# A change to a kernel

A Trainium2 kernel in Tile. Each change is traced through the code before it is run; then its result is given, and at the end why.

## The inputs

From the reference program:

~~~python
D_MODEL = 1024
BATCH = 1
SEQ = 512
DEPTH = 2
N_A_LAYERS = DEPTH // 2
N_B_LAYERS = DEPTH - N_A_LAYERS
D_FF = 4 * D_MODEL
NORM_EPS = 1e-6
NEG = -1e30
DIFF_HEAD_DIM = 64
DIFF_HEADS = D_MODEL // (2 * DIFF_HEAD_DIM)
Q_BLOCK = 128
REL_BUCKETS = 32
REL_MAX_DIST = 128
REL_HEADS = 2 * DIFF_HEADS
NSA_HEAD_DIM = 64
NSA_HEADS = D_MODEL // NSA_HEAD_DIM
NSA_KV_HEADS = 4
NSA_GROUP = NSA_HEADS // NSA_KV_HEADS
CMP_LEN = 32
CMP_STRIDE = 16
CMP_HIDDEN = 256
SLC_LEN = 64
SLC_TOPK = 16
SLC_FORCED_LOCAL = 2
FORCE_BONUS = 1e4
WINDOW = 512
NSA_Q_BLOCK = 32
NSA_IN_COLS = NSA_HEADS * NSA_HEAD_DIM + 3 * NSA_HEADS
KV_COLS = 6 * NSA_KV_HEADS * NSA_HEAD_DIM
N_A = DEPTH // 2
N_B = DEPTH - N_A
PLE_DIM = 256
EPS = 1e-6
ROPE_THETA = 10000.0
A_HEADS = 4
A_DQK = 128
A_DV = 256
A_QK = A_HEADS * A_DQK
A_VW = A_HEADS * A_DV
A_CONV = 4
A_CHUNK = 64
A_COLS = 2 * A_QK + 3 * A_VW + 2 * A_HEADS
B_KV_HEADS = 4
B_HD = 128
DILATED_GROUPS = ((128, 1), (512, 4), (2048, 16))
def setup_inputs(seed=0):
    out = dict(first_inputs(seed))
    for name, value in second_inputs(seed + 1).items():
        if name != "x":
            out[name + "_2"] = value
    return out
def setup_inputs(seed=0):
    import zlib
    import numpy as np
    out = dict(_drawn_inputs(seed))
    spreads = {}
    factors = {'attn_norm': 5.327,
     'mlp_norm': 2.79,
     'a_subln': 6.844,
     'kv_ada_b': 6.995,
     'kv_norm': 8.0,
     'cmp_pos': 4.37,
     'final_norm': 2.691,
     'norm_kv_2': 4.522,
     'knorm_2': 8.0,
     'norm_b_2': 4.578,
     'qnorm_b_2': 8.0,
     'ple_norm_2': 5.075}
    for name, (base, spread) in spreads.items():
        noise = np.random.default_rng([zlib.crc32(name.encode()), seed]).standard_normal(out[name].shape)
        drawn = base * np.exp(spread * noise) if base else spread * noise
        out[name] = __import__('jax').numpy.asarray(drawn.astype(out[name].dtype))
    for name, factor in factors.items():
        out[name] = (out[name] * factor).astype(out[name].dtype)
    return out
~~~

## The kernel

This version passes the check below. Parts that the changes do not touch are left out, as marked.

~~~python
import math
from contextlib import ExitStack
import concourse.bass as bass
import concourse.tile as tile
from concourse import mybir
from concourse._compat import with_exitstack
import concourse._compat as _compat
def _warn_once_fixed(msg, *args, **kwargs):
    kwargs.pop("level", None)
    pass
_compat.warn_once_per_call_stack = _warn_once_fixed
_compat.log.warn_once_per_call_stack = _warn_once_fixed
# ... lines 13 to 17 left out
FT = mybir.dt.float32
FR = mybir.dt.float32r
AF = mybir.ActivationFunctionType
OP = mybir.AluOpType
AX = mybir.AxisListType
PS = bass.MemoryType.PSUM
D = 1024
T = 512
NEG = -1e30
# ... lines 27 to 33 left out
def net_kernel(ctx, tc, A, out, dbg=None):
# ... lines 35 to 39 left out
    def ctile(p, shape, name, dt=FT, tag=None, bufs=None):
        return p.tile(shape, dt, name=name, tag=tag or name, bufs=bufs)
    cst = ctx.enter_context(tc.tile_pool(name="cst", bufs=1))
    xpool = ctx.enter_context(tc.tile_pool(name="xpool", bufs=1))
    wpool = ctx.enter_context(tc.tile_pool(name="wpool", bufs=5))
    work = ctx.enter_context(tc.tile_pool(name="work", bufs=10))
    tiny = ctx.enter_context(tc.tile_pool(name="tiny", bufs=24))
    psum = ctx.enter_context(tc.tile_pool(name="psum", bufs=1, space=PS))
    dram = ctx.enter_context(tc.tile_pool(name="dram", bufs=1, space=bass.MemoryType.DRAM))
    def wk():
        return work.tile([128, 512], FT, name="wk", tag="wk", bufs=10)
    def tn(n=1):
        return tiny.tile([128, n], FT, name="tn", tag="tn%d" % n, bufs=24 if n == 1 else 4)
# ... lines 53 to 55 left out
    def pt(tag):
        ring = RING[tag]
        i = turn.get(tag, 0)
        turn[tag] = i + 1
        t = ring[i % len(ring)]
        return psum.tile([128, 512], FT, name=tag, tag=t, bufs=PB[t])
    def rings(**kw):
        RING.update({k: v.split() for k, v in kw.items()})
    def dump(name, ap_sb, dst):
        nc.sync.dma_start(dst, ap_sb)
    act.preload_act_table_set("natural_log_exp_and_others")
    stc = ctile(cst, [8, 128], "stc")
    nc.sync.dma_start(stc, A["c"].rearrange("o (a b) -> (o a) b", b=128))
    ident = ctile(cst, [128, 128], "ident")
    nc.sync.dma_start(ident, A["k_ident"])
    onesR = ctile(cst, [128, 128], "onesR", FR)
    ones_ = wk()[:, :128]
    pool.memset(ones_, 1.0)
    dve.tensor_copy(onesR, ones_)
    ones = onesR.bitcast(FT)
    eps = ctile(cst, [128, 1], "eps")
    dve.memset(eps, EPS)
    one1 = ctile(cst, [128, 1], "one1")
    dve.memset(one1, 1.0)
    stA, stB, stC = wk()[:, :128], wk()[:, :128], wk()[:, :128]
    for s in (stA, stC):
        pool.memset(s, 0.0)
    at = {}
    def flat(a):
        names = "abcdef"[:len(a.shape)]
        return a if len(a.shape) == 1 else a.rearrange("%s -> (%s)" % (" ".join(names), " ".join(names)))
    def put(eng, s, i, r, nme):
        n = int(flat(A[nme]).shape[0]) // 128
        eng.dma_start(s[r:r + n], flat(A[nme]).rearrange("(a b) -> a b", b=128))
        at[nme] = (i, r)
        return r + n
    def put_first():
        put(nc.sync, stB, 1, 112, "attn_norm")
        put(nc.sync, stB, 1, 0, "ada_b")
        put(nc.sync, stB, 1, 96, "kv_ada_b")
    r = 0
    for nme in ["mlp_norm", "kv_norm", "final_norm", "norm_a_2", "norm_kv_2", "norm_b_2", "ple_norm_2", "hnorm_a_2"]:
        r = put(pool, stA, 0, r, nme)
    r = 0
    for nme in ["conv_a_2", "knorm_2", "qnorm_b_2", "a_subln"]:
        r = put(pool, stC, 2, r, nme)
    vec = ctile(cst, [128, 3, 128], "vec")
    def vec_T(i, s):
        p = pt("tp")
        pe.transpose(p[:, :128], s, ident)
        dve.tensor_copy(vec[:, i, :], p[:, :128])
    def V(nme, i=0, n=8):
        a, b = at[nme]
        return vec[:, a, b + i * n:b + i * n + n]
    cact = ctile(cst, [128, 8], "cact")
    rep32 = ctile(cst, [128, 128], "rep32")
    pool.dma_start(rep32, A["k_rep32"])
    ce = tn(8)
    p = pt("tp")
    pe.transpose(p[:, :8], stc, ident[:8, :8])
    cv_ = tn(8)
    dve.tensor_copy(cv_, p[:, :8])
    dve.tensor_scalar(ce, cv_, -80.0, None, op0=OP.max)
    act.activation(ce, ce, AF.Exp, scale=-1.0)
    dve.tensor_scalar(ce, ce, 1.0, None, op0=OP.add)
    dve.reciprocal(ce, ce)
    dve.tensor_mul(cact, cv_, ce)
    raws = {"n": 0}
    def raw_tile():
        return wpool.tile([128, 2048], FT, name="raw", tag="raw", bufs=2)
    class Stream:
# ... lines 127 to 129 left out
        def add(self, nk, ncols, mode, dmas):
            self.src.append((nk, ncols, mode, dmas))
        def prep_next(self):
            nk, ncols, mode, dmas = self.src[self.nprep]
            self.nprep += 1
            raw = raw_tile()
            rv = raw[:, :nk * ncols].rearrange("p (k c) -> p k c", k=nk)
            if mode == "zero":
                pool.memset(raw[:, :nk * ncols], 0.0)
            for dst, s in dmas:
                nc.sync.dma_start(dst(rv), s)
            if mode == "col":
                parts = [(0, nk, 0, ncols // 2), (0, nk, ncols // 2, ncols)]
            elif mode == "k":
                parts = [(0, nk // 2, 0, ncols), (nk // 2, nk, 0, ncols)]
            else:
                parts = [(0, nk, 0, ncols)]
            for k0, k1, c0, c1 in parts:
                n = (k1 - k0) * (c1 - c0)
                h = wpool.tile([128, 1024], FR, name="wh", tag="wh", bufs=5)
                l = wpool.tile([128, 1024], FR, name="wl", tag="wl", bufs=5)
                hv = h[:, :n].rearrange("p (k c) -> p k c", k=k1 - k0)
                lv = l[:, :n].rearrange("p (k c) -> p k c", k=k1 - k0)
                src = rv[:, k0:k1, c0:c1]
                act.activation(hv, src, AF.Copy)
                dve.tensor_sub(lv, src, hv.bitcast(FT))
                self.ready.append((hv, lv))
        def prefetch(self):
            while len(self.ready) < self.cur + self.LA and self.nprep < len(self.src):
                self.prep_next()
        def get(self, n):
            while len(self.ready) < min(self.cur + n, 10 ** 9):
                self.prep_next()
            got = self.ready[self.cur:self.cur + n]
            self.cur += n
            return got
    W = Stream()
    def wsrc(w, nk=8):
        return w.rearrange("(k p) c -> p k c", p=128)
    def add_block(w, c0, ncols=256, mode="col", nk=8, k0=0):
# ... lines 170 to 236 left out
    def mm3(ps, quads, start=True, stop=True):
# ... lines 238 to 243 left out
    def ftile(w, hH, hL, t0, t1, evac, nk=8):
        wh, wl = w
        ps = pt("mm")
# ... lines 247 to 249 left out
        ps = pt("mm")
# ... lines 251 to 257 left out
    def out_proj(hH, hL, evac, evac_last, na=6, nb=2):
# ... lines 259 to 264 left out
        for a, b in ((0, 256), (256, 512)):
            for ct in range(8):
                wh, wl = ws[ct // 4]
                c0 = (ct % 4) * 128
# ... lines 269 to 271 left out
    hH = ctile(cst, [128, 8, 512], "hH", FR)
    hL = ctile(cst, [128, 8, 512], "hL", FR)
    X = {}
# ... lines 275 to 278 left out
    class Norm:
        def __init__(self):
            self.acc = work.tile([128, 512], FT, name="accn", tag="accn", bufs=2)
            self.got = [False, False]
            self.R = None
        def add(self, ct, t0, t1):
            src = X["t"][:, ct, t0:t1]
            i = 0 if t0 == 0 else 1
            if not self.got[i]:
                act.activation(self.acc[:, t0:t1], src, AF.Square)
                self.got[i] = True
                if t1 == T:
                    self.got[1] = True
            else:
                sq = wk()
                act.activation(sq[:, :t1 - t0], src, AF.Square)
                dve.tensor_add(self.acc[:, t0:t1], self.acc[:, t0:t1], sq[:, :t1 - t0])
        def fin(self, t0, t1):
            self.R = self.acc
            ps = pt("s")
            n = t1 - t0
            pe.matmul(ps[:, :n], ones, self.acc[:, t0:t1], start=True, stop=True)
            rsq(self.R[:, t0:t1], ps[:, :n], 1.0 / D)
        def apply(self, G, sh, t0, t1, dH=None, dL=None):
            for c in range(8):
                t = wk()[:, :t1 - t0]
                dve.scalar_tensor_tensor(t, X["t"][:, c, t0:t1], G[:, c:c + 1], self.R[:, t0:t1],
                                         op0=OP.mult, op1=OP.mult)
                H, L = hH[:, c, t0:t1], hL[:, c, t0:t1]
                if sh is None:
                    split(H, L, t)
                else:
                    act.activation(H, t, AF.Identity, bias=sh[:, c:c + 1])
                    dve.scalar_tensor_tensor(L, t, sh[:, c:c + 1], H.bitcast(FT), op0=OP.add, op1=OP.subtract)
    def rsq(dst, src, scale):
        act.activation(dst, src, AF.Ln, scale=scale, bias=eps)
        act.activation(dst, dst, AF.Exp, scale=-0.5)
    def sigm(dst, src, keep=None):
        v = dst if keep is None else keep
        dve.tensor_scalar(v, src, -80.0, None, op0=OP.max)
        act.activation(dst, v, AF.Exp, scale=-1.0)
        act.activation(dst, dst, AF.Ln, bias=one1)
        act.activation(dst, dst, AF.Exp, scale=-1.0)
    mod = ctile(cst, [128, 112], "mod")
    def ada_src(chunk):
        if chunk < 12:
            return A["ada_w"][chunk // 6], (chunk % 6) * 1024
        return A["kv_ada_w"], (chunk - 12) * 1024
    def ada_load(st, chunk, j, kh):
        w, c0 = ada_src(chunk)
        c0 += j * 512
        raw = st.tile([128, 2048], FT, name="ar", tag="ar", bufs={"st0": 5, "st1": 1}.get(st.name, 2))
        rv = raw.rearrange("p (k c) -> p k c", k=4)
        nc.sync.dma_start(rv, wsrc(w)[:, kh * 4:kh * 4 + 4, c0:c0 + 512])
        return rv
    def ada_mac(acc, rv, k, kk):
        if kk == 0:
# ... lines 336 to 356 stand in the diff
        acc, tr = wk(), wk()
        if j == 0:
            part[chunk] = tn(32)
        for kh in range(2):
            rv = ada_load(st, chunk, j, kh)
            for k in range(4):
                ada_mac(acc, rv, k, kh * 4 + k)
        dve.transpose(out=tr, in_=acc)
        dve.tensor_reduce(part[chunk][:, 16 * j:16 * j + 16], tr.rearrange("p (b r) -> p b r", r=32), AX.X, OP.add)
        if j == 1:
            ps = pt("tp")
            pe.matmul(ps[:, :32], rep32, part[chunk], start=True, stop=True)
            for m in range(4):
                r = slice(32 * m, 32 * m + 32)
                dve.tensor_add(mod[r, chunk * 8:chunk * 8 + 8], ps[r, m:32:4], vec[r, 1, chunk * 8:chunk * 8 + 8])
# ... lines 372 to 374 left out
        def some(self, st, n=1):
            while n and self.left:
                ada(st, self.left.pop(0))
                n -= 1
    def M(chunk):
        return mod[:, chunk * 8:chunk * 8 + 8]
    def gain(nme, i, chunk):
        g = ctile(cst, [128, 8], "g_%s%d" % (nme, i))
        dve.scalar_tensor_tensor(g, M(chunk), 1.0, V(nme, i), op0=OP.add, op1=OP.mult)
        return g
    x = x_new()
    bias_r = dram.tile([16, 384], FT, name="bias_r", tag="bias_r")
# ... lines 387 to 397 stand in the diff
            for hf in range(2):
                ps = pt("tp")
                for i in range(4):
                    c0 = (hf * 4 + i) * 128
# ... lines 402 to 420 stand in the diff
                                        ap=[[0, 128], [64, 4], [1, 64]]))
        lsc = wk()[:, :128].rearrange("p (a d) -> p a d", a=2)
        lv = lamb.rearrange("p (a b) d -> p a b d", b=2)
        dve.tensor_mul(lsc, lv[:, :, 0, :], lv[:, :, 1, :])
        ls = tn(2)
        dve.tensor_reduce(ls, lsc, AX.X, OP.add)
        act.activation(ls, ls, AF.Exp)
        dve.tensor_sub(nlam, ls[:, 1:2], ls[:, 0:1])
        dve.tensor_scalar(nlam, nlam, lam_init, None, op0=OP.subtract)
    def bias_build():
        rb = wk()[:32, :16]
        nc.sync.dma_start(rb, A["rel_bias"])
        oh = wk()[:32, :256]
        nc.sync.dma_start(oh, A["k_onehot"])
        anti = wk()[:128, :128]
        nc.sync.dma_start(anti, A["k_anti"])
        brow = wk()[:16, :384]
        dve.memset(brow[:, 256:384], NEG)
        ps = pt("s")
        pe.matmul(ps[:16, :256], rb, oh, start=True, stop=True)
        dve.tensor_copy(brow[:, 0:256], ps[:16, :256])
        nc.sync.dma_start(bias_r, brow)
        for i in range(8):
            tz = wk()
            nc.sync.dma_start(tz.rearrange("p (a b) -> p a b", a=2), bass.AP(tensor=bias_r.tensor, offset=bias_r.offset + 2 * i * 384,
                                       ap=[[1, 128], [384, 2], [1, 256]]))
            ps = pt("s")
            pe.matmul(ps, anti, tz, start=True, stop=True)
            t = wk()
            act.activation(t, ps, AF.Copy)
            nc.sync.dma_start(bias_d[:, 2 * i:2 * i + 2, :].rearrange("p a b -> p (a b)"), t)
    def bias_tile(st, col, dst):
        pool.memset(dst[:, 0:256], 0.0)
        nc.sync.dma_start(dst[:, 256:512], bias_d[:, col, :])
    def x_back():
        x = x_new()
        for hf in range(2):
            nc.sync.dma_start(x[:, :, hf * 256:hf * 256 + 256], xs[:, :, hf * 256:hf * 256 + 256])
    def scaled(e, f0, f1=None, eng=None):
        if eng is act:
            if f1 is not None:
                dve.tensor_mul(f0, f0, f1)
            act.activation(e, e, AF.Copy, scale=f0)
        else:
            (eng or pool).tensor_scalar(e, e, f0, f1, op0=OP.mult, **({} if f1 is None else {"op1": OP.mult}))
        return e
    def pair_T(st, pr, probs):
        n = (3, 7)[pr]
        H = st.tile([128, n, 128], FR, name="aH%d" % pr, tag="aH%d" % pr, bufs=2 - pr)
        L = st.tile([128, n, 128], FR, name="aL%d" % pr, tag="aL%d" % pr, bufs=2 - pr)
# ... lines 471 to 476 left out
        for bank in banks:
            ps = pt("tp")
            for i, (e, kb) in enumerate(bank):
                pe.transpose(ps[:, i * 128:i * 128 + 128], e[:, kb * 128:kb * 128 + 128], ident)
            m = len(bank)
            split(H[:, i0:i0 + m, :], L[:, i0:i0 + m, :], ps[:, :m * 128].rearrange("p (b c) -> p b c", c=128))
            i0 += m
        out = []
        for kb in range(2 * pr + 2):
            i = 2 * kb
            j = min(i + 2, n)
            out.append((kb, (2 * pr + 2 - (j - i)) * 128, H[:, i:j, :].rearrange("p b c -> p (b c)"),
                        L[:, i:j, :].rearrange("p b c -> p (b c)")))
        return out
    def pv3(o, pr, movs, vH, vL, stop=True):
        seq = []
        for kb, c0, H, L in movs:
            d = o[:, c0:2 * pr * 128 + 256]
            seq += [(d, vH(kb), H), (d, vH(kb), L), (d, vL(kb), H)]
        for i, (d, s_, m_) in enumerate(seq):
            pe.matmul(d, s_, m_, start=i == 0, stop=i == len(seq) - 1)
    def at_tiles(st, bufs=1):
        return (st.tile([128, 13, 128], FR, name="atH", tag="atH", bufs=bufs),
                st.tile([128, 13, 128], FR, name="atL", tag="atL", bufs=bufs))
    def at_mov(t, kb):
        return t[:, 4 * kb:3 * kb + 4, :].rearrange("p b c -> p (b c)")
    def softmax_exp(s_ps, bias, w):
        sb = wk()[:, :w]
        nm, sm = tn(), tn()
        dve.tensor_tensor_reduce(out=sb, in0=s_ps, in1=bias, scale=-1.0, scalar=3e38, op0=OP.add, op1=OP.min,
                                 accum_out=nm)
        act.activation(sb, sb, AF.Exp, scale=-1.0, bias=nm, accum_out=sm)
        return sb, sm
    class Pipe:
        def __init__(self, lag, order):
            self.q, self.lag, self.order = [], lag, order
        def put(self, *parts):
            self.q.append([0, None, parts])
            self.step()
# ... lines 516 to 529 left out
    def resid(gt, nrm=None):
        def ev(ct, ps, t0, t1):
# ... lines 532 to 534 left out
            else:
                dve.scalar_tensor_tensor(xv, ps, gt[:, ct:ct + 1], xv, op0=OP.mult, op1=OP.add)
            if nrm is not None:
                nrm.add(ct, t0, t1)
        return ev
    def ple(st, l, pw):
        pin = ctile(st, [128, 4, 256], "pin")
        nc.sync.dma_start(pin, A["p_2"].rearrange("l o (tb t) d -> t (l o) tb d", t=128)[:, l])
        pH = ctile(st, [128, 2, 512], "pH", FR)
        pL = ctile(st, [128, 2, 512], "pL", FR)
        for k in range(2):
            ps = pt("tp")
            for tb in range(4):
                pe.transpose(ps[:, tb * 128:tb * 128 + 128], pin[:, tb, k * 128:k * 128 + 128], ident)
            split(pH[:, k, :], pL[:, k, :], ps)
        for ch in range(2):
            (wh, wl), = W.get(1)
            W.prefetch()
            for j in range(4):
                c0 = j * 128
                ps = pt("mm")
# ... lines 556 to 559 left out
                else:
                    mm3(ps, [(pH[:, k, c0:c0 + 128], pL[:, k, c0:c0 + 128], wh[:, k, :], wl[:, k, :])
                             for k in range(2)])
                    act.activation(pw[:, j, ch * 512:ch * 512 + 512], ps, AF.Copy)
    with tc.tile_pool(name="st1", bufs=1) as st:
        vsc = ctile(st, [128, 1], "vsc")
        dve.tensor_scalar(vsc, V("a_subln", 0, 1), 1.0 - lam_init, None, op0=OP.mult)
        def stack2(ps, t0, dst, scale, m, both):
            pass
        def qkv(hp):
            R = {}
            wq = W.get(2)
            for i in range(2):
                W.prefetch()
                h = 2 * hp + i
                qs = st.tile([128, 2, 512], FR, name="qs", tag="qs", bufs=2)
                def ev(ps, t0, t1, qs=qs):
                    for m in range(2):
                        a, b = (m * 64, m * 64 + 64), ((1 - m) * 64, (1 - m) * 64 + 64)
                        act.activation(qs[a[0]:a[1], m, :], ps[a[0]:a[1], :], AF.Copy, scale=0.125)
                        dve.scalar_tensor_tensor(qs[b[0]:b[1], m, :], ps[a[0]:a[1], :], 0.125,
                                                 qs[a[0]:a[1], m, :].bitcast(FT), op0=OP.mult, op1=OP.subtract)
                ftile(wq[i], hH, hL, 0, T, ev)
                R["q", h] = qs
            wkk = W.get(2)
            for i in range(2):
                W.prefetch()
# ... lines 587 to 589 left out
                def ev(ps, t0, t1, kh=kh, kl=kl):
                    for m in range(2):
                        a, b = (m * 64, m * 64 + 64), ((1 - m) * 64, (1 - m) * 64 + 64)
                        act.activation(kh[a[0]:a[1], m, :], ps[a[0]:a[1], :], AF.Copy)
                        act.activation(kh[b[0]:b[1], m, :], ps[a[0]:a[1], :], AF.Copy)
                        for d in (a, b):
                            dve.tensor_sub(kl[d[0]:d[1], m, :], ps[a[0]:a[1], :], kh[a[0]:a[1], m, :].bitcast(FT))
                ftile(wkk[i], hH, hL, 0, T, ev)
                R["k", h] = (kh, kl)
            wv = W.get(2)
            W.prefetch()
            vh = st.tile([128, 4, 256], FR, name="vh", tag="vh", bufs=2)
            vl = st.tile([128, 4, 256], FR, name="vl", tag="vl", bufs=2)
            for tb in range(4):
                vtile(wv, hH, hL, tb, lambda ps, tb: split(vh[:, tb, :], vl[:, tb, :], ps))
            R["v"] = (vh, vl)
            return R
        def attn(h, R, direct):
            qs = R["q", h]
            kh, kl = R["k", h]
            vh, vl = R["v"]
            e0 = (h % 2) * 128
            bt = st.tile([128, 2, 512], FT, name="bt", tag="bt", bufs=2)
            for m in range(2):
                bias_tile(st, 2 * h + m, bt[:, m, :])
            box = {}
            def front(pr):
                got = []
                for qb in (2 * pr, 2 * pr + 1):
                    w = 128 * qb + 128
                    q0 = qb * 128
                    ee = []
                    for m in range(2):
                        s = pt("s")
                        pe.matmul(s[:, :w], qs[:, m, q0:q0 + 128], kh[:, m, :w], start=True, stop=False)
                        pe.matmul(s[:, :w], qs[:, m, q0:q0 + 128], kl[:, m, :w], start=False, stop=True)
                        ee.append(softmax_exp(s[:, :w], bt[:, m, 512 - w:], w))
                    got.append(ee)
                return got
            def norm(got):
                probs = []
                for ee in got:
                    r0, r1 = tn(), tn()
                    dve.reciprocal(r1, ee[1][1])
                    dve.scalar_tensor_tensor(r1, r1, nlam, ee[0][1], op0=OP.mult, op1=OP.mult)
                    dve.reciprocal(r0, ee[0][1])
                    a = ee[1][0]
                    dve.scalar_tensor_tensor(a, a, r1, ee[0][0], op0=OP.mult, op1=OP.add)
                    probs.append(scaled(a, r0, eng=SE_A))
                return probs
            def back(pr, movs):
                if pr == 0:
                    box["o"] = pt("o")
# ... lines 643 to 647 left out
                act.activation(sq, o, AF.Square)
                ss = pt("s")
                pe.matmul(ss, ones, sq, start=True, stop=True)
                Rr = wk()
                rsq(Rr, ss, 1.0 / 128)
                dst = wk() if direct else y[:, h, :]
                dve.scalar_tensor_tensor(dst, o, vsc, Rr, op0=OP.mult, op1=OP.mult)
                if direct:
                    split(hH[:, h, :], hL[:, h, :], dst)
            for pr in range(2):
                pipe.put(lambda pr=pr: front(pr), norm, lambda p, pr=pr: pair_T(st, pr, p), lambda m, pr=pr: back(pr, m))
        later = Ada([2, 4, 3])
        bias_build()
        cur = qkv(0)
        lam()
        nc.sync.dma_start(xs, x)
        y = x_new()
        pipe = Pipe(*PIPE_A)
        for hp in range(4):
            W.prefetch()
            attn(2 * hp, cur, hp == 3)
            attn(2 * hp + 1, cur, hp == 3)
            if hp in (2, 3):
                pipe.flush()
            if hp < 3:
# ... lines 673 to 678 left out
        nrm = Norm()
        out_proj(hH, hL, resid(M(2)), resid(M(2), nrm))
    def check(name):
        if dbg is not None and name in dbg:
# ... lines 683 to 685 left out
    def mlp(l, nrm, nxt, g, sh, gt, later):
        halves(lambda a, b: (nrm.fin(a, b), nrm.apply(g, sh, a, b)))
        with tc.tile_pool(name="mlp%d" % l, bufs=1) as st:
# ... lines 689 to 699 left out
            def w1(n, half=False):
                if half:
                    ws = W.get(n)
                    for a, b in ((0, 256), (256, 512)):
                        for i, w in enumerate(ws):
                            ftile(w, hH, hL, a, b, lambda ps, t0, t1, i=i: ev1(n1["n"] + i, ps, t0, t1))
                        W.prefetch()
                    n1["n"] += n
                    return
                for _ in range(n):
                    w, = W.get(1)
                    W.prefetch()
                    ftile(w, hH, hL, 0, T, lambda ps, t0, t1, i=n1["n"]: ev1(i, ps, t0, t1))
# ... lines 713 to 756 left out
    with tc.tile_pool(name="st2", bufs=1) as st:
# ... lines 758 to 762 left out
        with tc.tile_pool(name="st2a", bufs=1) as s2:
# ... lines 764 to 886 left out
        with tc.tile_pool(name="st2b", bufs=1) as s2:
# ... lines 888 to 891 left out
            def qproj(g):
                R = {}
                ws = W.get(2)
                for i in range(2):
                    W.prefetch()
                    for rr in range(2):
                        R[2 * i + rr] = s2.tile([128, 2, 512], FR, name="qs", tag="qs", bufs=4)
                    def ev(ps, t0, t1, i=i):
                        for rr in range(2):
# ... lines 901 to 903 left out
                            act.activation(q[a[0]:a[1], hi, :], ps[a[0]:a[1], :], AF.Copy, scale=0.125)
                            act.activation(q[b[0]:b[1], 1 - hi, :], ps[a[0]:a[1], :], AF.Copy, scale=0.125)
                            dve.scalar_tensor_tensor(q[b[0]:b[1], hi, :], ps[a[0]:a[1], :], 0.125,
                                                     q[a[0]:a[1], hi, :].bitcast(FT), op0=OP.mult, op1=OP.subtract)
                            dve.scalar_tensor_tensor(q[a[0]:a[1], 1 - hi, :], ps[a[0]:a[1], :], 0.125,
                                                     q[a[0]:a[1], hi, :].bitcast(FT), op0=OP.mult, op1=OP.subtract)
                    ftile(ws[i], hH, hL, 0, T, ev)
                return R
            def cmp_probs(g, R):
                s = pt("s")
                for qb in range(4):
                    for rr in range(4):
                        c0 = qb * 128 + rr * 32
                        for i in range(2):
                            pe.matmul(s[:, c0:c0 + 32], R[rr][:, i, qb * 128:qb * 128 + 128], KcA[:, g, :],
                                      start=i == 0, stop=i == 1)
                sb = wk()
                for qb in range(4):
                    cs = slice(qb * 128, qb * 128 + 128)
                    dve.tensor_add(sb[:, cs].rearrange("p (r n) -> p r n", r=4),
                                   s[:, cs].rearrange("p (r n) -> p r n", r=4),
                                   cmask[:, qb, :].unsqueeze(1).to_broadcast([128, 4, 32]))
                v3 = sb.rearrange("p (a n) -> p a n", n=32)
                mx = tn(16)
# ... lines 928 to 930 left out
                sm = tn(16)
                dve.tensor_reduce(sm, v3, AX.X, OP.add)
# ... lines 933 to 936 left out
                dve.tensor_mul(v3, v3, sm.unsqueeze(2).to_broadcast([128, 16, 32]))
                pT = pt("tp")
                for qb in range(4):
                    pe.transpose(pT[:, qb * 128:qb * 128 + 128], sb[:, qb * 128:qb * 128 + 128], ident)
                pcH = s2.tile([128, 512], FR, name="pcH", tag="pcH", bufs=1)
                pcL = s2.tile([128, 512], FR, name="pcL", tag="pcL", bufs=1)
                split(pcH, pcL, pT)
                return pcH, pcL
            def attn(g, rr, R, pc, direct):
                h = 4 * g + rr
                q = R[rr]
                bt = s2.tile([128, 512], FT, name="bt", tag="bt", bufs=2)
                bias_tile(s2, h, bt)
                st_ = {}
                def begin():
                    o = st_["o"] = pt("o")
                    r0 = rr * 32
                    for i, mv in enumerate(pc):
                        pe.matmul(o, VC[r0:r0 + 32, g, :], mv[r0:r0 + 32, :], start=i == 0, stop=False,
                                  tile_position=(r0, 0))
                def end():
                    o = st_["o"]
                    t = wk()
                    act.activation(t[0:64], o[64:128, :], AF.Copy)
                    p0 = (h % 2) * 64
                    j = h // 2
                    if direct:
                        if h % 2 == 0:
                            X["yt"] = wk()
                        dst = X["yt"][p0:p0 + 64, :]
                    else:
                        dst = y[p0:p0 + 64, j, :]
                    dve.tensor_add(dst, o[0:64, :], t[0:64])
                    if direct and h % 2 == 1:
                        split(hH[:, j, :], hL[:, j, :], X["yt"])
                def front(b, pr):
                    got = []
                    for qb in (2 * pr, 2 * pr + 1):
                        w = 128 * qb + 128
                        q0 = qb * 128
                        s = pt("s")
                        for i in range(2):
                            pe.matmul(s[:, :w], q[:, i, q0:q0 + 128], KH[:, g, b, :w], start=i == 0, stop=i == 1)
                        got.append((qb,) + softmax_exp(s[:, :w], bt[:, 512 - w:], w))
                    return got
                def norm(b, got):
                    probs = []
                    for qb, e, sm in got:
                        cf = tn()
                        dve.reciprocal(cf, sm)
                        probs.append(scaled(e, cf, gt[:, qb, 3 * h + 1 + b:3 * h + 2 + b], SE_B[qb + 4 * b]))
                    return probs
                def back(b, pr, movs):
                    if b == 0 and pr == 0:
                        begin()
                    o = st_["o"]
                    for i, (kb, c0, H, L) in enumerate(movs):
                        last = b == 1 and pr == 1 and i == len(movs) - 1
                        for mv in (H, L):
                            pe.matmul(o[:, c0:2 * pr * 128 + 256], VB[:, b, kb, g, :], mv, start=False,
                                      stop=last and mv is L)
                    if b == 1 and pr == 1:
                        end()
                for b in range(2):
                    for pr in range(2):
                        pipe.put(lambda b=b, pr=pr: front(b, pr), lambda e, b=b: norm(b, e),
                                 lambda p, pr=pr: pair_T(s2, pr, p), lambda m, b=b, pr=pr: back(b, pr, m))
# ... lines 1004 to 1006 left out
            for g in range(4):
                W.prefetch()
# ... lines 1009 to 1020 left out
            nrm = Norm()
            out_proj(hH, hL, resid(M(8)), resid(M(8), nrm))
    if check("xa1"):
        return
    g_m1 = gain("mlp_norm", 1, 10)
    nf = Norm()
    mlp(1, nrm, nf, g_m1, M(9), M(11), Ada([]))
    if check("xm1"):
        return
    nrm = Norm()
# ... lines 1031 to 1034 left out
            dve.scalar_tensor_tensor(xv, xv, V("final_norm")[:, c:c + 1], nf.R[:, a:b], op0=OP.mult, op1=OP.mult)
# ... lines 1036 to 1042 left out
    with tc.tile_pool(name="st3", bufs=1) as st:
# ... lines 1044 to 1061 left out
        ps = pt("mm")
        mm3(ps[:64], [(gwh[:, k, :], gwl[:, k, :], hH[:, k, :], hL[:, k, :]) for k in range(8)])
        if True:
# ... lines 1065 to 1089 left out
            c0, c1 = r4("c0"), r4("c1")
# ... lines 1091 to 1105 left out
        def proj(hd):
            R = {}
            ws = W.get(2)
            for i, nme in enumerate("qk"):
                W.prefetch()
                H = st.tile([128, 512], FR, name=nme + "H", tag=nme + "H", bufs=2)
                L = st.tile([128, 512], FR, name=nme + "L", tag=nme + "L", bufs=2)
# ... lines 1113 to 1151 left out
        def attn(hd, R, direct):
# ... lines 1153 to 1184 left out
            ss = pt("s")
# ... lines 1186 to 1205 left out
                dve.scalar_tensor_tensor(ht, ht, V("hnorm_a_2")[:, ct:ct + 1], Rr, op0=OP.mult, op1=OP.mult)
# ... lines 1207 to 1222 left out
        nrm = Norm()
# ... lines 1224 to 1228 left out
    with tc.tile_pool(name="st4", bufs=1) as st:
# ... lines 1230 to 1252 left out
    with tc.tile_pool(name="st5", bufs=1) as st:
# ... lines 1254 to 1260 left out
        dve.tensor_scalar(qg, V("qnorm_b_2", 0, 1), 128 ** -0.5, None, op0=OP.mult)
# ... lines 1262 to 1265 left out
        def rope_ev(H, L, g):
            def ev(ps, t0, t1):
                sq = wk()
                act.activation(sq, ps, AF.Square)
                ss = pt("s")
# ... lines 1271 to 1284 left out
            ftile(ws[i], hH, hL, 0, T, rope_ev(kH[:, i, :], kL[:, i, :], V("knorm_2", 0, 1)))
# ... lines 1286 to 1309 left out
        def attn(h, R, direct):
            box = {}
            def front(pr):
                got = []
# ... lines 1314 to 1349 left out
            def back(pr, movs):
# ... lines 1351 to 1357 left out
                dst = wk() if direct else y[:, h, :]
# ... lines 1359 to 1366 left out
        for h in range(4):
            W.prefetch()
# ... lines 1369 to 1377 left out
        nrm = Norm()
        out_proj(hH, hL, resid(None), resid(None, nrm), 3, 1)
    if check("xd"):
        return
    halves(lambda a, b: (nrm.fin(a, b), nrm.apply(V("ple_norm_2", 1), None, a, b)))
    with tc.tile_pool(name="st6", bufs=1) as st:
# ... lines 1384 to 1386 left out
        def xtr(tb, cc):
            ps = pt("tp")
            for i in range(4):
                pe.transpose(ps[:, i * 128:i * 128 + 128], X["t"][:, cc * 4 + i, tb * 128:tb * 128 + 128], ident)
            dve.tensor_copy(xt[:, tb, cc * 512:cc * 512 + 512], ps)
        for grp in range(2):
            ws = [W.get(2), W.get(2)]
            for th in range(2):
                for b in range(2):
                    for tb in (2 * th, 2 * th + 1):
                        c0 = grp * 512 + b * 256
                        def ev(ps, tb, c0=c0):
                            g = wk()[:, :256]
                            sigm(g, ps)
                            dve.tensor_mul(g, g, pw[:, tb, c0:c0 + 256])
                            dve.tensor_add(g, g, xt[:, tb, c0:c0 + 256])
                            nc.sync.dma_start(out[0, tb * 128:tb * 128 + 128, c0:c0 + 256], g)
                        if b == 0:
                            xtr(tb, grp)
                        vtile(ws[b], hH, hL, tb, ev)
                W.prefetch()
_INS = ['x', 'c', 'rel_bias', 'ada_w', 'ada_b', 'attn_norm', 'mlp_norm', 'mlp_w1', 'mlp_w2', 'a_w_in',
        'a_w_out', 'a_lambda', 'a_subln', 'kv_ada_w', 'kv_ada_b', 'kv_norm', 'w_kv', 'cmp_pos', 'cmp_w1',
        'cmp_w2', 'b_w_in', 'b_w_out', 'final_norm', 'p_2', 'norm_a_2', 'w_in_a_2', 'conv_a_2', 'b_gate_a_2',
        'hnorm_a_2', 'w_out_a_2', 'norm_kv_2', 'w_kv_2', 'knorm_2', 'norm_b_2', 'w_in_b_2', 'qnorm_b_2',
        'w_out_b_2', 'ple_norm_2', 'w_ple_gate_2', 'w_ple_2']
_OUTS = [((1, 512, 1024), 'float32')]
def _constants():
    import numpy as np
    f = np.float32
    k = {"k_ident": np.eye(128, dtype=f), "k_anti": np.ascontiguousarray(np.eye(128, dtype=f)[::-1])}
    i32 = np.arange(128) % 32
    k["k_rep32"] = (i32[:, None] == i32[None, :]).astype(f)
    n = 255 - np.arange(256)
    nf = np.maximum(n, 1).astype(f)
    large = 16 + (np.log(nf / f(16)) / f(math.log(8.0)) * f(16)).astype(np.int32)
    b = np.where(n < 16, n, np.minimum(large, 31))
    k["k_onehot"] = ((np.arange(32)[:, None] == b[None, :]).astype(f)
                     - (np.arange(32)[:, None] == 31).astype(f))
    q = np.arange(128)[:, None, None, None]
    qb = np.arange(4)[None, :, None, None]
    nn = np.arange(32)[None, None, None, :]
    ok = (16 * nn + 31 <= qb * 128 + q) & (nn < 31)
    k["k_cmask"] = np.where(ok, f(0), f(NEG)).astype(f).reshape(128, 4, 32)
    k["k_rowv"] = (np.arange(128) >= 31).astype(f)[:, None]
    j, s = np.arange(128)[:, None], np.arange(128)[None, :]
    k["k_lmask"] = np.where(s >= j, f(0), f(NEG)).astype(f)
    sel = np.kron(np.eye(4, dtype=f), np.ones((1, 128), dtype=f))
    k["k_sel"] = np.zeros((64, 512), dtype=f)
    k["k_sel"][0:4] = sel
    k["k_sel"][32:36] = sel
    inv = f(10000.0) ** (-np.arange(0, 128, 2, dtype=f) / f(128))
    ang = np.arange(512, dtype=f)[:, None] * inv[None, :]
    c, sn = np.cos(ang).T.astype(f), np.sin(ang).T.astype(f)
    k["k_rope"] = np.stack([np.concatenate([c, c]), np.concatenate([sn, -sn])])
    ql, kl = np.arange(128)[:, None], np.arange(128)[None, :]
    z = lambda ok: np.where(ok, f(0), f(NEG)).astype(f)
# ... lines 1444 to 1448 left out
    k["k_dmask"] = np.concatenate(parts, axis=1)
    return {a: np.ascontiguousarray(v) for a, v in k.items()}
def kernel(**inputs):
# ... lines 1452 to 1458 left out
    vals = {name: _np.ascontiguousarray(inputs[name]) for name in _INS}
    vals.update(_constants())
    for name, a in vals.items():
        arrays[f"in_{name}_dram"] = a
        args[name] = nc.dram_tensor(f"in_{name}_dram", a.shape, _mybir.dt.from_np(a.dtype), kind="ExternalInput").ap()
    outs = []
    for i, (shape, dtype) in enumerate(_OUTS):
        dt = _mybir.dt.from_np(_np.dtype(dtype))
        outs.append(nc.dram_tensor(f"out_{i}_dram", shape, dt, kind="ExternalOutput").ap())
# ... lines 1468 to 1471 left out
~~~

## The check

Each version is built for the chip and then run in the instruction-level simulator with its race detector on. The run must end, and the outputs must be finite and agree with the reference within bounds. A version can fail by a data race, a semaphore race, a deadlock, NaN or inf, wrong values, a read of memory that it has not written, or a refusal by the build. The simulator fills memory that was never written with NaN and refuses most reads of bytes that still belong to an earlier tile. Tile gives a tile its slot at its first write; tiles of one tag take their slots in the order in which the code first writes them, while other ready work may be reordered; a deadlock over slots is found when the kernel is built. The race detector takes semaphore waits and drains, with what follows from them, as order. Queue order serves between TensorE's matmuls and transposes, except in the row-tile case below; on another engine it does not order a compute instruction's write after an earlier compute instruction's read, whatever the distance. It also counts as data races, when nothing orders them, two engines on one PSUM bank and 32-partition quadrant, reads included; two matmuls from different row tiles of one tiling mode into one bank and quadrant; and two Pool instructions in which different Q7 cores both read or both write the same 16 partitions, the cores being counted from each operand's start partition. A wait on an engine's compute instruction covers its earlier compute instructions. Most reads of SBUF or PSUM bytes last written under another tensor's name are refused, padding included.

## Change 1, to the kernel above

~~~diff
--- before.py
+++ after.py
@@ -336,21 +336,23 @@
             dve.tensor_scalar(acc, rv[:, k, :], cact[:, 0:1], None, op0=OP.mult)
         else:
             dve.scalar_tensor_tensor(acc, rv[:, k, :], cact[:, kk:kk + 1], acc, op0=OP.mult, op1=OP.add)
-    def ada_first(st, chunk, j):
+    def ada_first(st, chunk, j, n):
         acc = wk()
         rv = [ada_load(st, chunk, j, kh) for kh in range(2)]
-        n = 7
         for kk in range(n):
             ada_mac(acc, rv[kk // 4], kk % 4, kk)
         ps = pt("tp")
         for i in range(4):
-            o = ps[:, i:i + 1]
-            cs = slice(i * 128, i * 128 + 128)
             for kk in range(n, 8):
-                pe.matmul(o, rv[kk // 4][:, kk % 4, cs], cact[:, kk:kk + 1], start=kk == n, stop=False)
-            pe.matmul(o, acc[:, cs], ones[:, 0:1], start=False, stop=True)
-        col = chunk * 8 + j * 4
-        dve.tensor_add(mod[:, col:col + 4], ps[:, 0:4], vec[:, 1, col:col + 4])
+                pe.matmul(ps[:, i:i + 1], rv[kk // 4][:, kk % 4, i * 128:i * 128 + 128], cact[:, kk:kk + 1],
+                          start=kk == n, stop=kk == 7)
+        for i in range(4):
+            pe.matmul(ps[:, 4 + i:5 + i], acc[:, i * 128:i * 128 + 128], ones[:, 0:1], start=True, stop=True)
+        m = mod[:, chunk * 8 + j * 4:chunk * 8 + j * 4 + 4]
+        def fin():
+            dve.tensor_add(m, ps[:, 0:4], vec[:, 1, chunk * 8 + j * 4:chunk * 8 + j * 4 + 4])
+            dve.tensor_add(m, ps[:, 4:8], m)
+        return fin
     part = {}
     def ada(st, half):
         chunk, j = divmod(half, 2)
@@ -387,11 +389,11 @@
     bias_d = dram.tile([128, 16, 256], FT, name="bias_d", tag="bias_d")
     nlam = ctile(cst, [128, 1], "nlam")
     lam_init = 0.8 - 0.6 * math.exp(-0.3 * 0)
-    nrm = Norm()
     with tc.tile_pool(name="st0", bufs=1) as st:
         xsrc = A["x"].rearrange("o (tb t) d -> t (o tb) d", t=128)
-        for tb in range(4):
-            xin = st.tile([128, 1024], FT, name="xin", tag="xin", bufs=4)
+        ss = tn(4)
+        xins = [st.tile([128, 1024], FT, name="xin", tag="xin", bufs=4) for tb in range(4)]
+        for tb, xin in enumerate(xins):
             nc.sync.dma_start(xin, xsrc[:, tb])
             if tb == 3:
                 put_first()
@@ -402,19 +404,36 @@
                     pe.transpose(ps[:, i * 128:i * 128 + 128], xin[:, c0:c0 + 128], ident)
                 act.activation(x[:, hf * 4:hf * 4 + 4, tb * 128:tb * 128 + 128],
                                ps.rearrange("p (a b) -> p a b", a=4), AF.Copy)
+            act.activation(hH[:, 2 * tb:2 * tb + 2, :].rearrange("p a b -> p (a b)"), xin, AF.Square,
+                           accum_out=ss[:, tb:tb + 1])
         vec_T(1, stB)
-        for j in range(2):
-            ada_first(st, 1, j)
-        for c in range(8):
-            nrm.add(c, 0, T)
-        nrm.fin(0, T)
-        g0 = gain("attn_norm", 0, 1)
-        W.prefetch()
-        for j in range(2):
-            ada_first(st, 0, j)
+        rsq(ss, ss, 1.0 / D)
+        for tb, xin in enumerate(xins):
+            act.activation(xin, xin, AF.Copy, scale=ss[:, tb:tb + 1])
+        with tc.manual_schedule(engines={mybir.EngineType.DVE, mybir.EngineType.PE}):
+            a = ada_first(st, 1, 0, 6)
+            b = ada_first(st, 1, 1, 6)
+            a()
+            W.prep_next()
+            b()
+            g0 = gain("attn_norm", 0, 1)
+            ts = []
+            for c in range(8):
+                ps = pt("s")
+                for tb, xin in enumerate(xins):
+                    pe.transpose(ps[:, tb * 128:tb * 128 + 128], xin[:, c * 128:c * 128 + 128], ident)
+                ts.append(wk())
+                act.activation(ts[c], ps, AF.Copy, scale=g0[:, c:c + 1])
+            a = ada_first(st, 0, 0, 6)
+            b = ada_first(st, 0, 1, 7)
+            for c in range(8):
+                if c % 4 == 0:
+                    (b if c else a)()
+                H, L, sh = hH[:, c, :], hL[:, c, :], M(0)[:, c:c + 1]
+                act.activation(H, ts[c], AF.Identity, bias=sh)
+                dve.scalar_tensor_tensor(L, ts[c], sh, H.bitcast(FT), op0=OP.add, op1=OP.subtract)
         vec_T(0, stA)
         vec_T(2, stC)
-        nrm.apply(g0, M(0), 0, T)
     def lam():
         lamb = wk()[:, :256].rearrange("p (a d) -> p a d", a=4)
         nc.sync.dma_start(lamb, bass.AP(tensor=A["a_lambda"].tensor, offset=A["a_lambda"].offset,
~~~

### Trace

1. The diff, hunk by hunk.
- `ada_first` takes `n`. The rv matmuls go to `ps[:, 0:4]` and the acc matmuls to `ps[:, 4:8]`. The add into `mod` becomes two adds in a returned `fin`.
- The early `nrm = Norm()` goes. `ss = tn(4)` and a list of four `xin` tiles come in.
- A Square of each `xin` writes into `hH` as scratch, with `accum_out=ss[:, tb:tb + 1]`. `rsq` and an in-place scaling of `xin` follow.
- A `manual_schedule` block on DVE and PE holds four `ada_first` calls, `W.prep_next()`, `g0`, eight `ts` tiles (tag "wk", ring "s") and the final `hH`/`hL` writes.
- `nrm.apply` goes. `vec_T(0, stA)` and `vec_T(2, stC)` stay after the block.

2. PSUM groups in `ada_first`. For n=6, column i gets kk=6 with start and kk=7 with stop, then column i+1 starts. A start clears the bits of the whole bank in the written quadrants, so could it break a finished column? It clears bits, not data, and nothing accumulates onto column i afterwards. Columns 4 to 7 are single start+stop matmuls. For n=7, kk=7 carries both flags. The partial sums are sound.

3. `fin`. The first add is ps[:, 0:4] plus vec and the second is ps[:, 4:8] plus m. Each has one PSUM input, within the Trainium skill's PSUM rule that a VectorE instruction may take one tensor input from PSUM. M(1) is complete after `a()` and `b()`, and both precede `gain("attn_norm", 0, 1)`. For c=0 to 3, `a()` has filled columns 0 to 3 of M(0); at c=4, `b()` fills the rest.

4. Arithmetic of the norm. `xin` is [128 tokens, 1024], so `accum_out` gives one sum of squares per token. `rsq(ss, ss, 1.0 / D)` gives (mean + eps)^-0.5. The scaled `xin` is transposed, multiplied by g0 per channel, and shifted by M(0). This equals X·G·R + sh of the removed `apply`. The residual copy in `x` is taken from `xin` before the in-place scaling; the transposes are earlier readers, so Tile orders the scaling after them.

5. Operands. `hH[:, 2 * tb:2 * tb + 2, :]` is 2·512 = 1024 columns, matching `xin`; tb=3 ends at index 8. The four `accum_out` columns are all written before `rsq` reads `ss`. ACT takes a [128,1] scale pointer and may read PSUM, so the `ts` copies are legal. The later H writes replace the Square scratch under the same tile name.

6. Name `nrm`. The next printed reader is `out_proj(hH, hL, resid(M(2)), resid(M(2), nrm))`, preceded by its own `nrm = Norm()`. No stale use remains in the printed lines.

7. Tag "ar", 5 slots in st0. The first two calls load four tiles and the third loads a fifth and a sixth. The sixth needs an early tile released, which follows the macs and kk=6,7 matmuls of the first call, all earlier in order. No cycle.

8. `W.prep_next()`. Its DVE subs sit between `a()` and `b()` on DVE. They need the raw DMA and ACT's hv, neither of which depends on a later DVE or PE instruction. No cycle.

9. Tag "wk", 10 slots. Written before the block: `ones_`, `stA`, `stB`, `stC`. `ones_` dies at `dve.tensor_copy(onesR, ones_)` and `stB` at `vec_T(1, stB)`. `stA` and `stC` are written early by memset and pool DMAs, and their last reads are `vec_T(0, stA)` and `vec_T(2, stC)`, after the block. So 8 slots serve the block.
- First writes run acc1, acc2, ts[0] to ts[7], acc3, acc4.
- acc1 and acc2 are freed by their column-4-to-7 matmuls, before g0.
- ts[0] to ts[7] then take 8 slots: 8 + stA + stC = 10.
- acc3 is the eleventh live tile.

10. Can any `ts` be freed before acc3 is written? ts[0] is last read by `dve.scalar_tensor_tensor(L, ts[c], sh, ...)`, where `sh` is M(0). M(0) columns 0 to 3 come from `a()`, which reads `pe.matmul(ps[:, 4 + i:5 + i], acc[...` on acc3. So every `ts` waits on acc3 and acc3 waits on a slot.

11. Can `stA` or `stC` be freed first? Their readers are PE transposes placed after a block whose PE order is manual. Within that order PE stops at the acc3 matmuls. If the block's order also holds against following code, the transposes never issue. If outside PE work may move ahead, the transpose still needs a "tp" tile written after those of `ada_first(st, 0, 0, 6)` and `ada_first(st, 0, 1, 7)` within its tag. The second tile's first write stands behind the acc3 matmuls on PE. With a single "tp" tag this closes the cycle again. With two or more tags in the ring, `vec_T(0, stA)` might follow only the first tile and slip ahead, freeing one slot; that suffices, since acc4 can then reuse acc3's. The lines defining `RING` and `PB` are left out.

12. Ring "s" carries eight transposed tiles, each emptied by ACT into `ts[c]`. The first eight `ts` fit the free slots, so this stage proceeds. Tile orders PE and ACT on each bank.

13. Forecast. Values, PSUM flags and operand rules hold. The one serious finding is slots: eleven "wk" tiles are needed at once for ten slots, with `stA` and `stC` held until after a block that cannot finish without acc3. In program order this is a cycle the build would find. Only an early move of `vec_T(0, stA)` past the manual block would avoid it, and no printed line provides for that. Deadlock is the likeliest result, with a real chance that reordering saves it.

Verdict before the run: it deadlocks (chance of passing: 36 in 100).

### Result

The version deadlocked.

~~~text
DeadlockException: Deadlock detected!
Tile wk_325 (needed by I-330, InstTensorScalarPtr from kernel.py::336) is waiting for a slot of tag 'wk' (without tag= or offset=, a tile's tag is its name) of pool 'work' (bufs=10); all of that tag's slots are held by wk_274, wk_281, wk_288, wk_295, wk_302, wk_309, wk_316, wk_323, wk_88, wk_90.
Tile wh_487 (needed by I-489, InstActivation from kernel.py::154) is waiting for a slot of tag 'wh' (without tag= or offset=, a tile's tag is its name) of pool 'wpool' (bufs=5); all of that tag's slots are held by wh_257, wh_261, wh_473, wh_477, wh_483.
Tile raw_631 (needed by I-632, InstDMACopy from kernel.py::140) is waiting for a slot of tag 'raw' (without tag= or offset=, a tile's tag is its name) of pool 'wpool' (bufs=2); all of that tag's slots are held by raw_481, raw_551.
If the tiles on a line above must be live at the same time, raise bufs= for their tag or give some of them another tag.
  line 1487, in kernel: with _tile.TileContext(nc) as tc:
~~~

## Trying a fix

Steps 9 to 11 found it. `wk_325`, needed by I-330 at line 336, is the third `acc`; `wk_274` to `wk_323` are the eight `ts`, `wk_88` and `wk_90` are `stA` and `stC`. Both must be read before the block. The `wh` and `raw` lines likely follow from the stall.

~~~diff
--- before.py
+++ after.py
@@ -408,4 +408,6 @@
                            accum_out=ss[:, tb:tb + 1])
         vec_T(1, stB)
+        vec_T(0, stA)
+        vec_T(2, stC)
         rsq(ss, ss, 1.0 / D)
         for tb, xin in enumerate(xins):
@@ -433,6 +435,4 @@
                 act.activation(H, ts[c], AF.Identity, bias=sh)
                 dve.scalar_tensor_tensor(L, ts[c], sh, H.bitcast(FT), op0=OP.add, op1=OP.subtract)
-        vec_T(0, stA)
-        vec_T(2, stC)
     def lam():
         lamb = wk()[:, :256].rearrange("p (a d) -> p a d", a=4)
~~~

The transposes of `stA` and `stC` depend only on their fills, so both slots come free without the block. Eight `ts` and the last two `acc` then make exactly ten. The number of "tp" tiles is unchanged, but two move ahead of the block, which shifts the ring turns of its tiles if the ring's length does not divide two. A race or slot fault later in the kernel may still have been hidden. Chance of passing: 85 in 100.

The patched version passed the check.

The run confirms that moving the two `vec_T` calls ahead of the block cures the fault; the patched version was not run on a chip. The block and its order stay; the calls lose their place behind it. "Both must be read before the block" is too strong: another tag would serve too, and by the count one freed slot is enough, since the fourth `acc` can take the slot of the third. "depend only on their fills" omits `ident` and a "tp" tile. The `wh` and `raw` reading partly guesses at left-out lines.

## Why change 1 failed

The deciding rule is one slot per live tile of a tag, which comes from the code's `bufs=10` and the message. No slot came free for the third `acc`: the eight `ts` were held for reads that need `M(0)`, which needs that `acc`, and `stA` and `stC` were held for transposes written after the block. Before the change, both M(0) calls preceded `nrm.apply`, where each `t` died after its own channel. `stA` and `stC` could keep their slots until their `vec_T` calls, which also stood before `nrm.apply`.

On a chip. The build stops while the instructions are being ordered, so no program exists and nothing reaches a chip.

The trace in hindsight. The forecast was right. Steps 9 and 10 decided it.

Step 7 is false in "which follows the macs and kk=6,7 matmuls of the first call": the oldest "ar" tile is `rv[0]`, read only by macs kk 0 to 3; kk 6 and 7 read `rv[1]`. Its conclusion stands.

Step 11 left open whether `vec_T(0, stA)` could slip ahead, resting on the unseen `RING` and `PB` and on the manual block's behaviour. The first result settles that it did not. The patched version's pass bears out the values, flags and operands of steps 2 to 5 in the simulator.

To carry over. When a change keeps a loop's tiles live across later work, count every live tile of that tag, including staging tiles freed only after that work. Check whether freeing any of them depends on the tile still waiting.
